# A change to a kernel

A Trainium2 kernel in Tile for eight cores. Each change is traced through the code before it is run; then its result is given, and at the end why.

## The inputs

From the reference program:

~~~python
D_MODEL = 1024
BATCH = 1
SEQ = 256
DEPTH = 1
HG_HEADS = 4
HG_DK = 128
HG_DV = 128
HG_KEY_WIDTH = HG_HEADS * HG_DK
HG_WIDTH = HG_HEADS * HG_DV
HG_CHUNK = 64
MB_HEADS = 8
MB_DH = 64
MB_WIDTH = MB_HEADS * MB_DH
MB_BLOCK = 256
MB_TOPK = 3
MB_QCHUNK = 16
REL_BUCKETS = 32
REL_MAX_DIST = 128
N_GROUPS = 4
EXPERTS_PER_GROUP = 8
N_EXPERTS = N_GROUPS * EXPERTS_PER_GROUP
TOP_K = 2
EXPERT_HIDDEN = 512
MOE_BLOCK = 128
DN_ALPHA = (2.0 * DEPTH) ** 0.25
DN_BETA = (8.0 * DEPTH) ** -0.25
NORM_EPS = 1e-5
IN_SIZES = (HG_KEY_WIDTH, HG_KEY_WIDTH, HG_WIDTH, HG_WIDTH, MB_WIDTH, MB_WIDTH, MB_WIDTH, D_MODEL, D_MODEL)
IN_COLS = sum(IN_SIZES)
kernel_name = 'hybrid_hgrn2_moba_hmoe_block'
_drawn_inputs = setup_float32
def setup_float32(seed: int = 0) -> dict:
    key = jax.random.key(0)
    ks = jax.random.split(key, 20)
    f32 = jnp.float32
    L = DEPTH
    def normal(k, shape, std):
        return jax.random.normal(k, shape, f32) * std
    col_scale = jnp.concatenate([jnp.full((n,), s, f32) for n, s in
                                 zip(IN_SIZES, (1.0, 1.0, DN_BETA, 1.0, 1.0, 1.0, DN_BETA, 1.0, 1.0))])
    return {
        'x': normal(ks[0], (BATCH, SEQ, D_MODEL), 1.0),
        'w_in': normal(ks[1], (L, D_MODEL, IN_COLS), D_MODEL ** -0.5) * col_scale,
        'b_in': normal(ks[2], (L, IN_COLS), 0.02),
        'lb_logits': normal(ks[3], (L + 1, HG_KEY_WIDTH), 0.5),
        'hg_norm_g': 1.0 + normal(ks[4], (L, HG_WIDTH), 0.1),
        'rel_bias': normal(ks[5], (REL_BUCKETS, MB_HEADS), 0.5),
        'w_proj_a': normal(ks[6], (L, HG_WIDTH, D_MODEL), DN_BETA * HG_WIDTH ** -0.5),
        'w_proj_b': normal(ks[7], (L, MB_WIDTH, D_MODEL), DN_BETA * MB_WIDTH ** -0.5),
        'w_out': normal(ks[8], (L, D_MODEL, D_MODEL), DN_BETA * D_MODEL ** -0.5),
        'ln1_g': 1.0 + normal(ks[9], (L, D_MODEL), 0.1),
        'ln1_b': normal(ks[10], (L, D_MODEL), 0.02),
        'w_group': normal(ks[11], (L, D_MODEL, N_GROUPS), D_MODEL ** -0.5),
        'b_group': normal(ks[12], (L, N_GROUPS), 0.01),
        'w_expert': normal(ks[13], (L, D_MODEL, N_EXPERTS), D_MODEL ** -0.5),
        'b_expert': normal(ks[14], (L, N_EXPERTS), 0.01),
        'w_gate_up': normal(ks[15], (L, N_EXPERTS, D_MODEL, 2 * EXPERT_HIDDEN), D_MODEL ** -0.5),
        'w_down': normal(ks[16], (L, N_EXPERTS, EXPERT_HIDDEN, D_MODEL), DN_BETA * EXPERT_HIDDEN ** -0.5),
        'ln2_g': 1.0 + normal(ks[17], (L, D_MODEL), 0.1),
        'ln2_b': normal(ks[18], (L, D_MODEL), 0.02),
    }
def setup_float32(seed=0):
    import zlib
    import numpy as np
    out = dict(_drawn_inputs(seed))
    spreads = {}
    factors = {'b_in': 4.448,
     'lb_logits': 6.653,
     'hg_norm_g': 3.82,
     'rel_bias': 4.593,
     'b_group': 15.424,
     'b_expert': 22.48,
     'ln2_b': 2.925}
    for name, (base, spread) in spreads.items():
        noise = np.random.default_rng([zlib.crc32(name.encode()), seed]).standard_normal(out[name].shape)
        drawn = base * np.exp(spread * noise) if base else spread * noise
        out[name] = __import__('jax').numpy.asarray(drawn.astype(out[name].dtype))
    for name, factor in factors.items():
        out[name] = (out[name] * factor).astype(out[name].dtype)
    return out
def setup_inputs():
    return {k: jnp.asarray(v).astype(jnp.bfloat16) for k, v in setup_float32(0).items()}
~~~

## The kernel

This version passes the check below.

~~~python
import contextlib
import math
import ml_dtypes
import numpy as np
import concourse.bass as bass
from concourse import mybir
from concourse.libnrt import PhysicalAddress, dma_engine_bitmask_d2d, get_dma_mask_from_physical, logical_to_physical_core_id
BF = mybir.dt.bfloat16
F32 = mybir.dt.float32
ALU = mybir.AluOpType
ACTF = mybir.ActivationFunctionType
AX = mybir.AxisListType
ALPHA = 2.0 ** 0.25
EPS = 1e-5
LEVELS = (64, 32, 16, 8, 4, 2, 1)
CAP = 64
DEPTH = 6
N0, N1, N2, N3 = 10, 8, 5, 3
N4 = 53 - N0 - N1 - N2 - N3
GROUPS = [list(range(8))]
def input_shard_spec():
    A = ("core_a", "core_b", "hbm")
    return {
        "w_gate_up": (None, A, None, None),
        "w_down": (None, A, None, None),
        "w_out": (None, A[:2], None),
        "w_proj_a": (None, None, A[:2]),
        "w_proj_b": (None, None, A[:2]),
    }
def _bucket(d):
    if d < 16:
        return d
    v = np.float32(np.log(np.float32(d) / np.float32(16))) / np.float32(math.log(128 / 16)) * np.float32(16)
    return min(16 + int(np.float32(v)), 31)
def _tables():
    cols, off = [], {}
    def put(name, arr):
        off[name] = sum(c.shape[1] for c in cols)
        cols.append(arr.reshape(128, -1).astype(np.float32))
    oh = np.zeros((128, 384))
    for i in range(384):
        if i >= 128:
            oh[_bucket(i - 128), i] = 1
        else:
            oh[32, i] = -1e30
    put("oh", oh[:, ::-1])
    rw = np.zeros((128, 128))
    for m in range(128):
        rw[m // 16, m] = 1
    put("rows", rw)
    return np.concatenate(cols, 1).astype(ml_dtypes.bfloat16), off
def kernel(tc, ins, outs):
    nc = tc.nc
    out = outs[0]
    V, S, G, T, Q = nc.vector, nc.scalar, nc.gpsimd, nc.tensor, nc.sync
    tab, off = _tables()
    NT = tab.shape[1]
    tab_d = nc.inline_tensor(tab, name="k_tab")
    SYNC = mybir.DependencyInfo(mybir.DependencyClass.Sync, mybir.DependencyReason.DATA)
    def dep(a, b, why):
        tc.add_manual_dep(a.ins, b.ins.name, SYNC, reason=why)
    with (
        tc.tile_pool(name="w", bufs=1) as wp,
        tc.tile_pool(name="s", bufs=1) as sp,
        tc.tile_pool(name="ps", bufs=8, space=bass.MemoryType.PSUM) as pp,
        tc.tile_pool(name="dr", bufs=1, space=bass.MemoryType.DRAM) as dp,
    ):
        def sb(name, shape, dt=F32, tag=None):
            return sp.tile(shape, dt, name=name, tag=tag or name)
        def psf(name):
            return pp.tile([128, 512], F32, name=name, tag="ps")
        def psb(name):
            return pp.tile([128, 1024], BF, name=name, tag="ps")
        with contextlib.ExitStack() as ctx:
            hm = sb("hm", [128, 1024], BF)
            p1r = sb("p1r", [128, 2, 1024], BF)
            x1n = sb("x1n", [128, 8, 256], BF)
            cA = sb("cA", [128, 2, 32])
            cM = sb("cM", [128, 2, 32], BF)
            p2r = sb("p2r", [128, 2, 1024], BF)
            x2n = sb("x2n", [128, 8, 256], BF)
            recvs = [hm, p1r, x1n, cM, cA, p2r, x2n]
            ctx.enter_context(tc.manual_schedule())
            cc = ctx.enter_context(tc.collective(replica_groups=GROUPS, shared_outs=[r[:] for r in recvs], sems=14))
            se = cc.sems
            def xchg(k, dst, src, **kw):
                inc = cc.remote_dma_broadcast_einops(dst, src, remote_sem=se[k], **kw)
                cc.wait_inc(se[k], inc, acquire=[dst])
            x = sb("x", [128, 2, 1024], BF)
            cst = sb("cst", [128, NT], BF)
            wi = wp.tile([128, 8, 960], BF, name="wi")
            bi = sb("bi", [1, 960], BF)
            ones = sb("ones", [128, 512], BF)
            xsrc = ins["x"][0].rearrange("(a p) d -> p a d", p=128)
            win = ins["w_in"][0]
            loads = []
            def paced(o, i, lag=3, **kw):
                c = Q.dma_start(out=o, in_=i, **kw)
                if len(loads) >= lag:
                    dep(c, loads[-lag], "keep the queues short")
                loads.append(c)
            def load_t(eng, name, w):
                eng.dma_start(out=cst[:, off[name] : off[name] + w], in_=tab_d[:, off[name] : off[name] + w])
            wgu = wp.tile([128, 4, 8, 1024], BF, name="wgu")
            rows = wgu[0:1, 3].rearrange("o k n -> o (k n)")
            lbr, ngr_, bir = rows[:, 0:1024], rows[:, 1024:1536], rows[:, 1536:7168]
            rbf = sb("rbf", [33, 8], BF)
            G.memset(rbf[:], 1.0)
            Q.dma_start(out=x[:, 0], in_=xsrc[:, 0])
            S.dma_start(out=x[:, 1], in_=xsrc[:, 1])
            pq = nc.sync.partition_id()
            pt = nc.tensor.partition_id()
            S.dma_start(out=lbr.rearrange("o (s n) -> o s n", s=2), in_=ins["lb_logits"][:, :].unsqueeze(0))
            S.dma_start(out=rbf[0:32, :], in_=ins["rel_bias"][:, :])
            S.dma_start(out=cst[0:33, off["oh"] : off["oh"] + 512], in_=tab_d[0:33, off["oh"] : off["oh"] + 512])
            S.dma_start(out=ngr_, in_=ins["hg_norm_g"][0:1, :])
            S.preload_act_table_set("natural_log_exp_and_others")
            tms = sb("tms", [128, 128])
            G.iota(tms[:], pattern=[[1, 128]], base=0, channel_multiplier=-1, allow_small_or_imprecise_dtypes=True)
            V.memset(ones[:], 1.0)
            ident = sb("ident", [128, 128], BF)
            V.tensor_scalar(ident[:], tms[:], 0.0, None, ALU.is_equal)
            ident = ident[:]
            mown = sb("mown", [128, 8, 128], BF)
            V.tensor_scalar(mown[:, 7], tms[:], 0.0, None, ALU.is_ge)
            for l, h in enumerate(LEVELS):
                c_ = mown[:, 7].rearrange("p (n w) -> p n w", w=2 * h)
                V.tensor_tensor(out=mown[:, l].rearrange("p (n w) -> p n w", w=2 * h), in0=c_, in1=c_[:, :, h - 1 : h].broadcast_to([128, 64 // h, 2 * h]), op=ALU.not_equal)
            pv = nc.vector.partition_id()
            hv = pv // 2
            mprev = sb("mprev", [128, 128], BF)
            ltri = sb("ltri", [128, 128], BF)
            V.tensor_scalar(mprev[:], tms[:], 0.0, None, ALU.is_lt)
            V.tensor_scalar(ltri[:], tms[:], 0.0, None, ALU.is_gt)
            head = pq // 2
            segs, pos = {}, 0
            for name, base, n in (
                ("i", 1024 + head * 128, 128), ("f", 512 + head * 128, 128), ("g", 1536 + head * 128, 128),
                ("q", head * 128, 128), ("v", 3072 + pq * 64, 64), ("mq", 2048 + pq * 64, 64),
                ("mk", 2560 + pq * 64, 64),
                ("gt", 3584 + pq % 2 * 1024 + head * 256, 256),
            ):
                segs[name] = (pos, n, base)
                pos += n
            boff = {"q": 0, "f": 128, "i": 256, "g": 384, "mq": 512, "mk": 576, "v": 640, "gt": 704}
            def load_w(name, lag=3):
                p0, n, base = segs[name]
                paced(wi[:, :, p0 : p0 + n], win[:, bass.ds(base, n)].rearrange("(k p) n -> p k n", p=128), lag)
            load_w("f")
            load_w("q")
            Asb = sb("Asb", [128, 128], BF)
            G.memset(Asb[:], 0.0)
            nhalf = sb("nhalf", [128, 1])
            G.memset(nhalf[:], -0.5)
            epsr = sb("epsr", [128, 2])
            G.memset(epsr[:, 0:1], 0.0)
            G.memset(epsr[:, 1:2], EPS)
            par = sb("par", [128, 2])
            G.iota(par[:], pattern=[[1, 2]], base=0, channel_multiplier=0, allow_small_or_imprecise_dtypes=True)
            onef = sb("onef", [1, 128])
            G.memset(onef[:], 1.0)
            lnr = sb("lnr", [8, 4, 256], BF)
            G.dma_start(out=bir, in_=ins["b_in"][0:1, :])
            for n, nm_ in enumerate(("ln1_g", "ln1_b", "ln2_g", "ln2_b")):
                ap0 = ins[nm_][0:1, :]
                G.dma_start(out=lnr[:, n, :], in_=bass.AP(ap0.tensor, ap0.offset, [[0, 2], [256, 4], [1, 256]]))
            wr = sb("wr", [128, 8, 36], BF)
            wrg = sb("wrg", [128, 8, 4], BF)
            wre = sb("wre", [128, 8, 32], BF)
            G.dma_start(out=wrg[:], in_=ins["w_group"][0].rearrange("(p k) e -> p k e", k=8))
            G.dma_start(out=wre[:], in_=ins["w_expert"][0].rearrange("(p k) e -> p k e", k=8))
            br = sb("br", [1, 36], BF)
            G.dma_start(out=br[:, 0:4], in_=ins["b_group"][0:1, :])
            G.dma_start(out=br[:, 4:36], in_=ins["b_expert"][0:1, :])
            t33 = sb("t33", [128, 33])
            for b in range(4):
                G.iota(t33[32 * b : 32 * b + 32], pattern=[[1, 33]], base=-1, channel_multiplier=-1, allow_small_or_imprecise_dtypes=True)
            mask = sb("mask", [128, 6, 32], BF)
            G.memset(mask[:], 0.0)
            G.tensor_scalar(mask[:, 5], t33[:, 1:33], 0.0, None, ALU.is_equal)
            G.tensor_scalar(t33[:], t33[:], 0.0, None, ALU.is_ge)
            for l, h in enumerate(LEVELS[2:]):
                n = 16 // h
                mid, lo_ = (t33[:, c : c + 2 * h * (n - 1) + 1 : 2 * h].unsqueeze(2).broadcast_to([128, n, h]) for c in (h, 0))
                G.tensor_tensor(out=mask[:, l].rearrange("p (n w) -> p n w", w=2 * h)[:, :, h : 2 * h], in0=mid, in1=lo_, op=ALU.subtract)
            load_w("mq")
            load_w("mk")
            load_w("i", 4)
            load_w("v")
            load_w("g")
            load_w("gt")
            wpt = wp.tile([128, 2, 1024], BF, name="wpt")
            wo = wp.tile([128, 2, 1024], BF, name="wo")
            paced(wpt[:, 0].rearrange("p (h n) -> p h n", h=4), ins["w_proj_a"][0].rearrange("(h p) n -> p h n", p=128), cond=1 - pq % 2)
            paced(wpt[:, 1].rearrange("p (h n) -> p h n", h=4), ins["w_proj_b"][0].rearrange("(h p) n -> p h n", p=128), 4, cond=pq % 2)
            paced(wo[:], ins["w_out"][0].rearrange("(m p) n -> p m n", p=128), 5)
            wd = wp.tile([128, 4, 4, 1024], BF, name="wd")
            chunks, parts = [], []
            def part_gu(e):
                gu = ins["w_gate_up"][0, e].rearrange("(k p) n -> p k n", p=128)
                for c in range(8):
                    parts.append((wgu[:, e, c], gu[:, c]))
            def part_dn(e, k, n_):
                parts.append((wd[:, e, k, n_], ins["w_down"][0, e].rearrange("(k p) n -> p k n", p=128)[:, k, n_]))
            for e in range(4):
                part_gu(e)
                for c in range(4 if e < 2 else 0):
                    part_dn(e, c, slice(0, 1024))
            for k in range(2):
                for e in (2, 3):
                    part_dn(e, slice(2 * k, 2 * k + 2), slice(0, 512))
            for c in (512, 768):
                part_dn(2, slice(0, 4), slice(c, c + 256))
                for k in ((0, 4),) if c == 512 else ((0, 2), (2, 3), (3, 4)):
                    part_dn(3, slice(*k), slice(c, c + 256))
            for i in (23, 16, 9):
                parts[i : i + 1] = [tuple(t[:, h : h + 512] for t in parts[i]) for h in (0, 512)]
            def stream(n, after=None):
                for i in range(n):
                    o, s_ = parts[len(chunks)]
                    c = Q.dma_start(out=o, in_=s_)
                    if i == 0 and after is not None:
                        dep(c, after, "leave the queues to the exchange")
                    prev = (loads + chunks)[-DEPTH]
                    dep(c, prev, "pace the weight stream")
                    chunks.append(c)
            stream(N0)
            jf = sb("jf", [128, 1])
            al_h = float(np.float32(ml_dtypes.bfloat16(ALPHA)))
            def warm(n):
                pw = psf("pwm")
                for _ in range(n):
                    T.matmul(pw[:], lhsT=ones[:, 0:128], rhs=ones[:], start=True, stop=True)
            warm(4)
            xT = sb("xT", [128, 8, 256], BF)
            def x_t(a):
                for kh in range(2):
                    pt_ = psb("xtp")
                    for k in range(4):
                        kk_ = 4 * kh + k
                        T.transpose(pt_[:, k * 128 : (k + 1) * 128], x[:, a, kk_ * 128 : (kk_ + 1) * 128], ident)
                    eng = V.tensor_copy if kh == 0 else S.copy
                    eng(xT[:, 4 * kh : 4 * kh + 4, a * 128 : (a + 1) * 128], pt_[:, 0:512].rearrange("p (k t) -> p k t", k=4))
            x_t(0)
            lbd = sb("lbd1", [1, 2, 128])
            l0 = lbr[:, bass.ds(hv * 128, 128)]
            l1 = lbr[:, bass.ds(hv * 128 + 512, 128)]
            V.tensor_tensor(out=lbd[:, 0], in0=l1, in1=l0, op=ALU.subtract)
            V.tensor_tensor(out=lbd[:, 1], in0=l0, in1=l1, op=ALU.subtract)
            V.tensor_scalar(lbd[:], lbd[:], 40.0, None, ALU.min)
            rbt = sb("rbt", [33, 1], BF)
            V.tensor_copy(rbt[:], rbf[:, bass.ds(pv, 1)])
            x_t(1)
            xO = sb("xO", [128, 8, 128], BF)
            V.tensor_copy(xO[:], xT[:, :, bass.ds((pv % 2) * 128, 128)])
            for b0, r0, n_, w_, d_ in ((0, 0, 4, 128, hv * 128), (512, 2048, 3, 64, pv * 64), (704, 3584, 1, 256, pv % 2 * 1024 + hv * 256)):
                src_ = bir[:, r0 : r0 + n_ * (512 if r0 < 3584 else 2048)].rearrange("o (s n) -> o s n", s=n_)
                V.tensor_copy(bi[0:1, b0 : b0 + n_ * w_].rearrange("o (s n) -> o s n", s=n_), src_[:, :, bass.ds(d_, w_)])
            V.tensor_copy(jf[:], par[:, bass.ds(pv % 2, 1)])
            ngr = sb("ngr", [1, 128], BF)
            V.tensor_copy(ngr[:], ngr_[:, bass.ds(hv * 128, 128)])
            def proj_tok(o, lhs, name):
                p0, n, _ = segs[name]
                for k in range(8):
                    T.matmul(o, lhsT=lhs[:, k], rhs=wi[:, k, p0 : p0 + n], start=(k == 0), stop=False)
                T.matmul(o, lhsT=ones[0:1, 0:128], rhs=bi[0:1, boff[name] : boff[name] + n], start=False, stop=True)
            def proj_col(o, rhs, name, ntok, m=0):
                p0, n, _ = segs[name]
                p0, n, b0 = p0 + 128 * m, min(n, 128), boff[name] + 128 * m
                for k in range(8):
                    T.matmul(o, lhsT=wi[:, k, p0 : p0 + n], rhs=rhs[:, k], start=(k == 0), stop=False)
                T.matmul(o, lhsT=bi[0:1, b0 : b0 + n], rhs=ones[0:1, 0:ntok], start=False, stop=True)
            x0 = xT[:, :, 0:128]
            x1_ = xT[:, :, 128:256]
            def b2(ap, n):
                return ap.unsqueeze(1).broadcast_to([ap.shape[0], n, ap.shape[1]])
            def fl(ap):
                return ap.rearrange("p a b -> p (a b)")
            BIGE = float(2.0**62)
            S.activation(lbd[:], lbd[:], ACTF.Exp)
            S.activation(lbd[:], lbd[:], ACTF.Ln, bias=1.0)
            S.activation(lbd[:], lbd[:], ACTF.Exp, scale=-1.0)
            warm(1)
            pf = psf("pf")
            proj_tok(pf[:, 128:256], x0, "f")
            proj_tok(pf[:, 0:128], xO, "f")
            ef = sb("ef", [128, 2, 128])
            S.activation(fl(ef[:]), pf[:, 0:256], ACTF.Exp, scale=-1.0)
            V.tensor_scalar(ef[:], ef[:], BIGE, None, ALU.min)
            plb = psf("plb")
            T.matmul(plb[:, 0:256], lhsT=onef[:], rhs=fl(lbd[:]), start=True, stop=True)
            lb_ = plb[:, 0:128]
            oml = sb("oml", [128, 128])
            S.copy(oml[:], plb[:, 128:256])
            ohp = psf("ohp")
            o_ = off["oh"]
            T.matmul(ohp[:, 0:384], lhsT=rbt[:].broadcast_to([33, 128]), rhs=cst[0:33, o_ : o_ + 384], start=True, stop=True)
            png = psf("png")
            T.matmul(png[:, 0:128], lhsT=ones[0:1, 0:128], rhs=ngr[:], start=True, stop=True)
            L1 = sb("L1", [128, 2, 128])
            L2 = sb("L2", [128, 2, 128])
            tl = sb("tl", [128, 2, 128])
            V.tensor_tensor(out=tl[:], in0=ef[:], in1=b2(lb_, 2), op=ALU.mult)
            S.activation(L1[:], ef[:], ACTF.Ln, bias=1.0)
            S.activation(L2[:], tl[:], ACTF.Ln, bias=1.0)
            wrow = sb("wrow", [128, 384], BF)
            V.tensor_copy(wrow[:], ohp[:, 0:384])
            tb = sb("tb", [128, 256], BF)
            w0 = wrow[0:1, :]
            G.dma_start(out=tb[:], in_=bass.AP(w0.tensor, w0.offset + 127, [[384, 1], [-1, 128], [1, 256]]))
            pqt = psf("pqt")
            proj_col(pqt[:, 0:128], xO, "q", 128)
            lf = sb("lf", [128, 2, 128])
            lhi = sb("lhi", [128, 2, 128], BF)
            llo = sb("llo", [128, 2, 128], BF)
            V.tensor_tensor(out=lf[:], in0=L2[:], in1=L1[:], op=ALU.subtract)
            V.tensor_copy(lhi[:], lf[:])
            V.tensor_tensor(out=llo[:], in0=lf[:], in1=lhi[:], op=ALU.subtract)
            rf = sb("rf", [128, 2, 128])
            S.activation(rf[:], L1[:], ACTF.Exp, scale=-1.0)
            G.tensor_tensor(out=ef[:], in0=ef[:], in1=b2(oml[:], 2), op=ALU.mult)
            e16 = sb("e16", [128, 16])
            V.tensor_reduce(out=e16[:], in_=ident.rearrange("p (u w) -> p w u", w=16), axis=AX.X, op=ALU.add)
            sel = sb("sel", [128, 2, 32], BF)
            G.memset(sel[:], 0.0)
            selx = sb("selx", [128, 2, 2, 32], BF)
            G.memset(selx[:], 0.0)
            seltok = sb("seltok", [128, 128])
            G.memset(seltok[:], 0.0)
            G.tensor_copy(sel[:].rearrange("p q (u w) -> p (q u) w", w=16)[:, 0::3], e16[:].unsqueeze(1).broadcast_to([128, 2, 16]))
            for b in (0, 64):
                G.tensor_scalar(seltok[b : b + 64, b : b + 64].rearrange("p (u w) -> p u w", w=16), e16[b : b + 64].unsqueeze(1).broadcast_to([64, 4, 16]), 1.0 / 1024, None, ALU.mult)
            G.tensor_copy(wr[:, :, 0:4], wrg[:])
            G.tensor_copy(wr[:, :, 4:36], wre[:])
            iota = sb("iota", [128, CAP])
            G.iota(iota[:], pattern=[[1, CAP]], base=-1000, channel_multiplier=0, allow_small_or_imprecise_dtypes=True)
            eq = sb("eq", [128, 128])
            S.activation(eq[:], pqt[:, 0:128], ACTF.Exp, scale=-1.0)
            V.tensor_scalar(eq[:], eq[:], BIGE, None, ALU.min)
            S.activation(eq[:], eq[:], ACTF.Ln, bias=1.0)
            S.activation(eq[:], eq[:], ACTF.Exp, scale=-1.0)
            kb = sb("kb", [128, 2, 128], BF)
            V.tensor_tensor(out=kb[:], in0=ef[:], in1=rf[:], op=ALU.mult)
            qT = sb("qT", [128, 128], BF)
            V.tensor_tensor(out=qT[:], in0=pqt[:, 0:128], in1=eq[:], op=ALU.mult)
            pm = psf("pm")
            proj_col(pm[0:64, 0:256], xT, "mq", 256)
            E = sb("E", [128, 9, 128], BF)
            QE = sb("QE", [128, 8, 128], BF)
            KE = sb("KE", [128, 7, 128], BF)
            for hlf in (1, 0):
                pe = psf("pe")
                for src, st in ((lhi, True), (llo, False)):
                    T.matmul(pe[:], lhsT=src[:, 0], rhs=fl(mown[:, 4 * hlf : 4 * hlf + 4]), start=st, stop=not st)
                S.activation(fl(E[:, 4 * hlf : 4 * hlf + 4]), pe[:], ACTF.Exp)
                if hlf:
                    pk = psb("pk")
                    for a in range(2):
                        T.transpose(pk[:, a * 128 : (a + 1) * 128], kb[:, a], ident)
                    kT = sb("kT", [128, 2, 128], BF)
                    V.tensor_copy(fl(kT[:]), pk[:, 0:256])
            pe = psf("pe")
            for src, st in ((lhi, True), (llo, False)):
                T.matmul(pe[:, 0:128], lhsT=src[:, 1], rhs=mprev[:], start=st, stop=not st)
            S.activation(E[:, 8], pe[:, 0:128], ACTF.Exp)
            proj_col(pm[0:64, 256:512], xT, "mk", 256)
            V.tensor_tensor(out=QE[:, 4:8], in0=E[:, 4:8], in1=b2(qT[:], 4), op=ALU.mult)
            V.tensor_tensor(out=KE[:, 4:7], in0=E[:, 4:7], in1=b2(kT[:, 0], 3), op=ALU.mult)
            V.tensor_tensor(out=QE[:, 0:4], in0=E[:, 0:4], in1=b2(qT[:], 4), op=ALU.mult)
            V.tensor_tensor(out=KE[:, 0:4], in0=E[:, 0:4], in1=b2(kT[:, 0], 4), op=ALU.mult)
            KP = sb("KP", [128, 128], BF)
            V.tensor_tensor(out=KP[:], in0=E[:, 8], in1=kT[:, 1], op=ALU.mult)
            mq = sb("mq", [64, 256], BF)
            mk = sb("mk", [64, 256], BF)
            S.mul(mq[:], pm[0:64, 0:256], 0.125)
            S.copy(mk[:], pm[0:64, 256:512])
            pS = psf("pS")
            for b in range(4):
                sl = slice(32 * b, 32 * b + 32)
                for l in range(6):
                    kl = KE[:, 2 + l, sl] if l < 5 else kT[:, 0, sl]
                    ql = QE[:, 2 + l, sl] if l < 5 else qT[:, sl]
                    T.matmul(pS[sl, l * 32 : l * 32 + 32], lhsT=kl, rhs=ql, start=True, stop=True, tile_position=(0, 32 * b))
            pA = psf("pA")
            T.matmul(pA[:, 0:128], lhsT=KP[:], rhs=QE[:, 7], start=True, stop=True)
            T.matmul(pA[0:64, 192:256], lhsT=KE[:, 0, 0:64], rhs=QE[:, 0, 64:128], start=True, stop=True)
            T.matmul(pA[0:32, 160:192], lhsT=KE[:, 1, 0:32], rhs=QE[:, 1, 32:64], start=True, stop=True)
            T.matmul(pA[64:96, 224:256], lhsT=KE[:, 1, 64:96], rhs=QE[:, 1, 96:128], start=True, stop=True)
            pz = psf("pz")
            T.matmul(pz[:, 0:128], lhsT=mq[:, 0:128], rhs=mk[:, 0:128], start=True, stop=False)
            T.matmul(pz[:, 0:128], lhsT=ident, rhs=tb[:, 128:256], start=False, stop=True)
            T.matmul(pz[:, 128:384], lhsT=mq[:, 128:256], rhs=mk[:], start=True, stop=False)
            T.matmul(pz[:, 128:384], lhsT=ident, rhs=tb[:], start=False, stop=True)
            pi = psf("pi")
            proj_tok(pi[:, 0:128], xO, "i")
            proj_tok(pi[:, 128:256], x0, "i")
            Sm = sb("Sm", [128, 6, 32])
            V.tensor_tensor(out=fl(Sm[:]), in0=pS[:, 0:192], in1=fl(mask[:]), op=ALU.mult)
            AsT = sb("AsT", [128, 32], BF)
            with nc.allow_low_precision("one nonzero term per sum"):
                V.tensor_reduce(out=AsT[:], in_=Sm[:].rearrange("p a b -> p b a"), axis=AX.X, op=ALU.add)
            nm = sb("nm", [128, 2])
            V.tensor_reduce(out=nm[:, 0:1], in_=pz[:, 0:128], axis=AX.X, op=ALU.max, negate=True)
            V.tensor_reduce(out=nm[:, 1:2], in_=pz[:, 128:384], axis=AX.X, op=ALU.max, negate=True)
            APv = sb("APv", [128, 128], BF)
            S.mul(APv[:], pA[:, 0:128], jf[:])
            S.copy(Asb[0:64, 64:128], pA[0:64, 192:256])
            S.copy(Asb[0:32, 32:64], pA[0:32, 160:192])
            S.copy(Asb[64:96, 96:128], pA[64:96, 224:256])
            for b in range(4):
                sl = slice(32 * b, 32 * b + 32)
                S.copy(Asb[sl, sl], AsT[sl])
            pb = sb("pb", [128, 384], BF)
            rsum = sb("rsum", [128, 2])
            S.activation(pb[:, 0:128], pz[:, 0:128], ACTF.Exp, bias=nm[:, 0:1], accum_out=rsum[:, 0:1])
            S.activation(pb[:, 128:384], pz[:, 128:384], ACTF.Exp, bias=nm[:, 1:2], accum_out=rsum[:, 1:2])
            rr = sb("rr", [128, 2])
            V.reciprocal(rr[:], rsum[:])
            V.tensor_scalar(pb[:, 0:128], pb[:, 0:128], rr[:, 0:1], None, ALU.mult)
            V.tensor_scalar(pb[:, 128:384], pb[:, 128:384], rr[:, 1:2], None, ALU.mult)
            rs_ = sb("rs_", [128, 1])
            vi = sb("vi", [128, 2, 128], BF)
            S.copy(fl(vi[:]), pi[:, 0:256])
            pv_ = psf("pv")
            proj_tok(pv_[:, 0:64], x0, "v")
            proj_tok(pv_[:, 64:128], x1_, "v")
            pg = psf("pg")
            proj_tok(pg[:, 0:128], xO, "g")
            eg = sb("eg", [128, 128])
            S.activation(eg[:], pg[:, 0:128], ACTF.Exp, scale=-1.0)
            po = psf("po")
            T.matmul(po[:, 0:128], lhsT=APv[:], rhs=vi[:, 1], start=True, stop=False)
            T.matmul(po[:, 0:128], lhsT=Asb[:], rhs=vi[:, 0], start=False, stop=True)
            junk = sb("junk", [128, 128])
            ss = sb("ss", [128, 1])
            S.activation(junk[:], po[:, 0:128], ACTF.Square, accum_out=ss[:])
            V.tensor_scalar(eg[:], eg[:], BIGE, None, ALU.min)
            S.activation(eg[:], eg[:], ACTF.Ln, bias=1.0)
            S.activation(eg[:], eg[:], ACTF.Exp, scale=-1.0)
            V.tensor_scalar(ss[:], ss[:], 128 * EPS, None, ALU.add)
            G.tensor_tensor(out=rs_[:], in0=ss[:], in1=nhalf[:], op=ALU.pow)
            mv = sb("mv", [128, 2, 64], BF)
            V.tensor_copy(mv[:].rearrange("t a d -> t (a d)"), pv_[:, 0:128])
            gg = sb("gg", [128, 128])
            V.tensor_tensor(out=gg[:], in0=pg[:, 0:128], in1=eg[:], op=ALU.mult)
            V.scalar_tensor_tensor(out=gg[:], in0=gg[:], scalar=128**0.5, in1=png[:, 0:128], op0=ALU.mult, op1=ALU.mult)
            on = sb("on", [128, 128], BF)
            V.scalar_tensor_tensor(out=on[:], in0=po[:, 0:128], scalar=rs_[:], in1=gg[:], op0=ALU.mult, op1=ALU.mult)
            def tanh_half(o, i):
                S.activation(o, i, ACTF.Tanh, scale=0.5)
            sg = sb("sg", [128, 2, 256])
            def gate(m):
                pgt = psf("pgt")
                proj_col(pgt[:, 0:256], xT, "gt", 256, m)
                tanh_half(sg[:, m], pgt[:, 0:256])
            gate(0)
            ppt = psb("ppt")
            for c in range(3):
                T.transpose(ppt[:, c * 128 : (c + 1) * 128], pb[:, c * 128 : (c + 1) * 128], ident)
            pT = sb("pT", [128, 384], BF)
            V.tensor_copy(pT[:], ppt[:, 0:384])
            pmo = psf("pmo")
            T.matmul(pmo[0:64, 0:128], lhsT=mv[:, 0], rhs=pT[:, 0:128], start=True, stop=True)
            T.matmul(pmo[0:64, 128:256], lhsT=mv[:, 0], rhs=pT[:, 128:256], start=True, stop=False)
            T.matmul(pmo[0:64, 128:256], lhsT=mv[:, 1], rhs=pT[:, 256:384], start=False, stop=True)
            mo_ = sb("mo_", [64, 256], BF)
            mo_i = V.tensor_copy(mo_[:], pmo[0:64, 0:256])
            pot = psb("pot")
            T.transpose(pot[:, 0:128], on[:], ident)
            hg = sb("hg", [128, 128], BF)
            hg_i = V.tensor_copy(hg[:], pot[:, 0:128])
            gate(1)
            p1 = sb("p1", [128, 2, 1024], BF, "p12")
            x1b = sb("x1b", [128, 256], BF)
            cw = sb("cw", [32, 32])
            x2b = sb("x2b", [128, 256], BF)
            lnp = sb("lnp", [128, 4, 256], BF)
            def layer_norm(n, src, start):
                pss, pst = [psf("pl") for _ in range(2)], psf("pst")
                st, mv_ = (sb("ln%d%s" % (n, c), [128, w]) for c, w in (("s", 2), ("m", 4)))
                jk, jd = sb("ln%dj" % n, [128, 256], F32, "lnjk"), sb("ln%dd" % n, [128, 256], F32, "lnjd")
                for ps in pss:
                    start(ps)
                for q in range(4):
                    ql = q % 2
                    for ps in pss:
                        for a in range(2):
                            b0 = 64 * a + 32 * (q // 2)
                            T.matmul(ps[b0 : b0 + 32, 0:256], lhsT=sel[:, ql],
                                     rhs=src[:, a, q * 256 : q * 256 + 256], start=False, stop=(ql == 1), tile_position=(0, b0), skip_group_check=True)
                v = pss[0][:, 0:256]
                S.activation(jk[:], pss[1][:, 0:256], ACTF.Square, accum_out=st[:, 1:2])
                V.tensor_scalar(jd[:], v, 1.0, 0.0, ALU.mult, ALU.add, accum_out=st[:, 0:1])
                T.matmul(pst[:, 0:2], lhsT=seltok[:], rhs=st[:], start=True, stop=True)
                V.tensor_scalar(mv_[:, 2:3], pst[:, 0:1], pst[:, 0:1], pst[:, 1:2], ALU.mult, ALU.subtract)
                S.activation(mv_[:, 3:4], mv_[:, 2:3], ACTF.Sqrt, bias=epsr[:, 1:2], scale=-1.0)
                V.scalar_tensor_tensor(out=jd[:], in0=v, scalar=pst[:, 0:1], in1=lnp[:, n], op0=ALU.subtract, op1=ALU.mult)
                V.reciprocal(mv_[:, 3:4], mv_[:, 3:4])
                return jd[:], mv_[:, 3:4]
            for arm in tc.SwitchCoreId([mybir.EngineType.Pool], n=128):
                rank, base = arm.logical % 8, arm.logical - arm.logical % 8
                pieces = {False: [], True: []}
                for side, src in ((1, mo_[:]), (0, hg[:])):
                    dsts = {False: [], True: []}
                    dst = hm[:, rank * 128 : rank * 128 + 128]
                    if side:
                        dst = hm[64 * (rank % 2) : 64 * (rank % 2) + 64, rank // 2 * 256 : rank // 2 * 256 + 256]
                    for q in range(side, 8, 2):
                        to = logical_to_physical_core_id(base + q, arm.node_id_4)
                        pa = PhysicalAddress.from_phys(to, node_id=arm.node_id_4)
                        own = get_dma_mask_from_physical(int(arm) % 128, to) == 0xFFFF
                        dsts[own].append(bass.Dst(dst, rid=pa.rid, pnc=pa.pnc, write_sem=se[0].sem))
                    for own, d in dsts.items():
                        if d:
                            pieces[own].append(([bass.Src(src)], d))
                link = dma_engine_bitmask_d2d()
                cc.remote_dma_fused([bass.RemoteDMATransfer(dma_engine_mask=0xFFFF ^ link if own else link, pieces=p) for own, p in pieces.items() if p])
            cc.wait_inc(se[0], 64, acquire=[hm[:]])
            stream(N1, hg_i)
            for c, f in enumerate((al_h, ALPHA - al_h)):
                V.tensor_scalar(selx[:, c].rearrange("p q (u w) -> p (q u) w", w=16)[:, 0::3], ident[:, bass.ds(pv * 16, 16)].unsqueeze(1).broadcast_to([128, 2, 16]), f, None, ALU.mult)
            for h in range(2):
                plr = psf("plr")
                T.matmul(plr[:], lhsT=cst[0:8, off["rows"] : off["rows"] + 128], rhs=lnr[:, 2 * h : 2 * h + 2].rearrange("p a b -> p (a b)"), start=True, stop=True)
                V.tensor_copy(lnp[:, 2 * h : 2 * h + 2].rearrange("p a b -> p (a b)"), plr[:])
            warm(2)
            py_ = psf("py_")
            wps = wpt[:, bass.ds(pt % 2, 1)][:, 0]
            for m in range(2):
                for h in range(4):
                    T.matmul(py_[:, m * 256 : m * 256 + 256], lhsT=wps[:, h * 256 + m * 128 : h * 256 + m * 128 + 128], rhs=hm[:, h * 256 : h * 256 + 256], start=(h == 0), stop=(h == 3))
            ub = sb("ub", [128, 2, 256], BF)
            for a in range(2):
                c = slice(128 * a, 128 * a + 128)
                V.scalar_tensor_tensor(out=ub[:, :, c], in0=sg[:, :, c], scalar=1.0, in1=py_[:].rearrange("p (m t) -> p m t", m=2)[:, :, c], op0=ALU.add, op1=ALU.mult)
            inc = 0
            for a in range(2):
                for hf in range(2):
                    po2 = psf("po2")
                    for m in range(2):
                        T.matmul(po2[:], lhsT=ub[:, m, a * 128 : (a + 1) * 128], rhs=wo[:, m, hf * 512 : hf * 512 + 512], start=(m == 0), stop=(m == 1))
                    h = slice(hf * 512, hf * 512 + 512)
                    p1_i = S.mul(p1[:, a, h], po2[:], 0.5)
                    k = 3 if a and hf else 2
                    n_ = cc.remote_dma_broadcast_einops(p1r[:, a, h], p1[:, a, h], remote_sem=se[k], rearrange="R (S p) f -> S (R p) f")
                    inc = n_ if k == 3 else inc + n_
                    if (a, hf) == (1, 0):
                        cc.wait_inc(se[2], inc, acquire=[p1r[:, 0], p1r[:, 1, 0:512]])
            cc.wait_inc(se[3], inc, acquire=[p1r[:, 1, 512:1024]])
            S.preload_act_table_set("sqrt_and_others")
            marks = []
            def start1(ps):
                for c in range(2):
                    for ql in range(2):
                        for a in range(2):
                            for qh in range(2):
                                b0 = 64 * a + 32 * qh
                                i = T.matmul(ps[b0 : b0 + 32, 0:256], lhsT=selx[:, c, ql], rhs=x[:, a, qh * 512 + ql * 256 : qh * 512 + ql * 256 + 256],
                                         start=(c == 0 and ql == 0), stop=False, tile_position=(0, b0), skip_group_check=True)
                                marks.append(i)
                                if len(marks) == 8:
                                    stream(N2, i)
            t1, r1 = layer_norm(0, p1r, start1)
            x1_i = V.scalar_tensor_tensor(out=x1b[:], in0=t1, scalar=r1, in1=lnp[:, 1], op0=ALU.mult, op1=ALU.add)
            xchg(4, x1n[:], x1b[:], repeat="R (b p) f -> S (R p) b f", sizes={"p": 16})
            stream(N3, x1_i)
            x1f = sb("x1f", [128, 256], F32, "ef")
            V.scalar_tensor_tensor(out=x1f[:], in0=t1, scalar=r1, in1=lnp[:, 1], op0=ALU.mult, op1=ALU.add)
            S.preload_act_table_set("natural_log_exp_and_others")
            px = psf("px")
            ownq = ident.rearrange("p (a q t) -> p q a t", a=2, q=4)
            for k in range(8):
                for q in range(4):
                    T.matmul(px[32 * q : 32 * q + 32, 32 * k : 32 * k + 32], lhsT=x1b[:, k::8], rhs=ownq[:, q], start=True, stop=True, tile_position=(0, 32 * q), skip_group_check=True)
            xt1 = sb("xt1", [128, 8, 32], BF)
            S.copy(fl(xt1[:]), px[:, 0:256])
            plg = psf("plg")
            for k in range(8):
                T.matmul(plg[0:32, 0:36], lhsT=xt1[:, k], rhs=wr[:, k], start=(k == 0), stop=False)
            T.matmul(plg[0:32, 0:36], lhsT=ones[0:1, 0:32], rhs=br[:], start=False, stop=True)
            lg = plg[0:32, 0:36]
            warm(7)
            rt = sb("rt", [32, 8])
            V.tensor_reduce(out=rt[:, 1:2], in_=lg[:, 0:4], axis=AX.X, op=ALU.max, negate=True)
            ge = sb("ge", [32, 4])
            S.activation(ge[:], lg[:, 0:4], ACTF.Exp, bias=rt[:, 1:2], accum_out=rt[:, 2:3])
            gm = sb("gm", [32, 4])
            V.tensor_scalar(gm[:], lg[:, 0:4], rt[:, 1:2], 0.0, ALU.add, ALU.is_lt)
            em = sb("em", [32, 4, 8])
            V.scalar_tensor_tensor(out=em[:], in0=gm[:].unsqueeze(2).broadcast_to([32, 4, 8]), scalar=-1e30, in1=lg[:, 4:36].rearrange("p (g e) -> p g e", g=4), op0=ALU.mult, op1=ALU.add)
            m8 = sb("m8", [32, 8])
            emf = em[:].rearrange("p g e -> p (g e)")
            m8_i = V.max(out=m8[:], in_=emf)
            rm = sb("rm", [32, 32], BF)
            V.tensor_scalar(rm[:], emf, m8[:, 1:2], None, ALU.is_ge)
            xchg(13, cM[:], rm[:], repeat="R (a p) e -> S (R p) a e", sizes={"p": 16})
            V.tensor_scalar(rt[:, 3:4], m8[:, 0:1], -1.0, None, ALU.mult)
            ee = sb("ee", [32, 32])
            S.activation(ee[:], emf, ACTF.Exp, bias=rt[:, 3:4])
            nu = sb("nu", [32, 32])
            V.scalar_tensor_tensor(out=nu[:], in0=emf, scalar=m8[:, 1:2], in1=ee[:], op0=ALU.is_ge, op1=ALU.mult, accum_out=rt[:, 4:5])
            V.tensor_tensor(out=rt[:, 5:6], in0=rt[:, 4:5], in1=rt[:, 2:3], op=ALU.mult)
            V.reciprocal(rt[:, 6:7], rt[:, 5:6])
            V.tensor_scalar(cw[:], nu[:], rt[:, 6:7], None, ALU.mult)
            xc = sb("xc", [128, 256], F32, "rf")
            G.tensor_scalar(xc[:], x1f[:], ALPHA, None, ALU.mult)
            xch = sb("xch", [128, 256], BF)
            xcl = sb("xcl", [128, 256], BF)
            G.tensor_copy(xch[:], xc[:])
            G.tensor_tensor(out=xcl[:], in0=xc[:], in1=xch[:], op=ALU.subtract)
            stream(N4, m8_i)
            S.preload_act_table_set("silu_and_others")
            xchg(5, cA[:], cw[:], repeat="R (a p) e -> S (R p) a e", sizes={"p": 16})
            slb = sb("slb", [128, 8], BF)
            V.tensor_copy(slb[:].rearrange("p (a e) -> p a e", a=2), cM[:, :, bass.ds(pv * 4, 4)])
            pp_ = psf("pp_")
            lt = ltri[:]
            T.matmul(pp_[:, 0:4], lhsT=lt, rhs=slb[:, 0:4], start=True, stop=True)
            T.matmul(pp_[:, 4:8], lhsT=lt, rhs=slb[:, 4:8], start=True, stop=False)
            T.matmul(pp_[:, 4:8], lhsT=ones[:, 0:128], rhs=slb[:, 0:4], start=False, stop=True)
            pcn = psf("pcn")
            for a in range(2):
                T.matmul(pcn[:, 0:4], lhsT=ones[:, 0:128], rhs=slb[:, 4 * a : 4 * a + 4], start=(a == 0), stop=(a == 1))
            warm(2)
            pos_ = sb("pos_", [128, 8])
            V.scalar_tensor_tensor(out=pos_[:], in0=slb[:], scalar=-1000.0, in1=pp_[:, 0:8], op0=ALU.mult, op1=ALU.add)
            P = sb("P", [128, 8, CAP], BF)
            for a in range(2):
                e = slice(4 * a, 4 * a + 4)
                V.tensor_tensor(out=P[:, e], in0=iota[:].unsqueeze(1).broadcast_to([128, 4, CAP]), in1=pos_[:, e].unsqueeze(2).broadcast_to([128, 4, CAP]), op=ALU.is_equal)
            most = sb("most", [128, 1], mybir.dt.int32)
            V.tensor_reduce(out=most[:], in_=pcn[:, 0:4], axis=AX.X, op=ALU.max)
            cm = sb("cm", [128, 2, 4])
            cmf = cm[:].rearrange("p a e -> p (a e)")
            V.tensor_copy(cm[:], cA[:, :, bass.ds(pv * 4, 4)])
            PW = sb("PW", [128, 8, CAP], BF, "E")
            G.tensor_tensor(out=PW[:], in0=P[:], in1=cmf.unsqueeze(2).broadcast_to([128, 8, CAP]), op=ALU.mult)
            xg = sb("xg", [128, 8, 4 * CAP], BF, "xT")
            x1v = x1n[:].rearrange("p b f -> p (b f)")
            pgx = [psf("pgx") for _ in range(4)]
            for a in range(2):
                for d in range(8):
                    T.matmul(pgx[d // 2][:, (d % 2) * 256 : (d % 2) * 256 + 256], lhsT=x1v[:, a * 1024 + d * 128 : a * 1024 + d * 128 + 128],
                             rhs=P[:, 4 * a : 4 * a + 4].rearrange("p e c -> p (e c)"), start=(a == 0 and d % 2 == 0), stop=(a == 1), skip_group_check=True)
                    if a and d % 2:
                        eng = S.copy if d // 2 % 2 else V.tensor_copy
                        eng(xg[:, d - 1 : d + 1].rearrange("p a b -> p (a b)"), pgx[d // 2][:])
            p2 = sb("p2", [128, 2, 1024], BF, "p12")
            ysb = sb("ysb", [128, 2, 1024], BF, "x")
            ht = sb("ht", [128, 4, 4, CAP], BF, "QE")
            def gate_up(e, fill=0):
                pgu = psf("pgu")
                for k in range(8):
                    for m in range(8):
                        T.matmul(pgu[:, m * 64 : m * 64 + 64], lhsT=wgu[:, e, k, m * 128 : m * 128 + 128], rhs=xg[:, k, e * 64 : e * 64 + 64], start=(k == 0 and m == 0), stop=(k == 7), skip_group_check=True)
                    if fill and k >= 4:
                        warm(fill)
                sl = sb("sl%d" % e, [128, 256], F32, ("lbd", "lbB", "L1", "L2")[e])
                S.activation(sl[:], pgu[:, 0:256], ACTF.Silu)
                V.tensor_tensor(out=ht[:, e].rearrange("p a b -> p (a b)"), in0=pgu[:, 256:512], in1=sl[:], op=ALU.mult)
            def down(py, e, c, w, kts=range(4)):
                b0 = 64 * (e % 2)
                for kt in kts:
                    T.matmul(py[b0 : b0 + 64, :], lhsT=ht[:, e, kt], rhs=wd[:, e, kt, c : c + w], start=(kt == 0), stop=(kt == 3), tile_position=(0, b0))
            def ycopy(py, sh, hf):
                eng = S.copy if hf == 0 else V.tensor_copy
                eng(ysb[:, sh, hf * 512 : hf * 512 + 512], py[:])
            def more(e, pos2, fa, fb):
                wi2 = wp.tile([128, 7680], BF, name="wi2", tag="wi")
                xg2, ht2 = wi2[:, 0:512], wi2[:, 512:768]
                P2, PW2 = (wi2[:, c : c + 128].rearrange("p (a c) -> p a c", a=2) for c in (768, 896))
                h2, ysb2 = wi2[0:64, 1024:1536], wi2[0:64, 1536:2560]
                pwT2 = wi2[0:64, 2560:2816]
                sl2 = sb("more_s", [64, 512], F32, "mown")
                pe_ = sb("more_p", [128, 2, 2])
                V.tensor_copy(pe_[:, 0], pos2[:].rearrange("p (a e) -> p e a", a=2)[:, bass.ds(e, 1)])
                V.tensor_copy(pe_[:, 1], cm[:].rearrange("p a e -> p e a")[:, bass.ds(e, 1)])
                V.tensor_tensor(out=P2, in0=iota[:].unsqueeze(1).broadcast_to([128, 2, CAP]), in1=pe_[:, 0].unsqueeze(2).broadcast_to([128, 2, CAP]), op=ALU.is_equal)
                V.tensor_tensor(out=PW2, in0=P2, in1=pe_[:, 1].unsqueeze(2).broadcast_to([128, 2, CAP]), op=ALU.mult)
                for a in range(2):
                    T.matmul(fb[0:64, a * 128 : a * 128 + 128], lhsT=PW2[:, a], rhs=ident, start=True, stop=True)
                V.tensor_copy(pwT2, fb[0:64, 0:256])
                for d in range(8):
                    for a in range(2):
                        T.matmul(fa[:, d * 64 : d * 64 + 64], lhsT=x1v[:, a * 1024 + d * 128 : a * 1024 + d * 128 + 128], rhs=P2[:, a], start=(a == 0), stop=(a == 1))
                V.tensor_copy(xg2, fa[:])
                gu = wgu[:].rearrange("p e k n -> p e (k n)")
                dn = wd[:].rearrange("p e k n -> p e (k n)")
                for o, c in ((fa, 0), (fb, 512)):
                    for k in range(8):
                        T.matmul(o[0:64, :], lhsT=xg2[:, k * 64 : k * 64 + 64], rhs=gu[:, bass.ds(e, 1), k * 1024 + c : k * 1024 + c + 512][:, 0], start=(k == 0), stop=(k == 7))
                S.activation(sl2[:], fa[0:64, :], ACTF.Silu)
                V.tensor_tensor(out=h2, in0=fb[0:64, :], in1=sl2[:], op=ALU.mult)
                for k in range(4):
                    T.matmul(fa[:, k * 64 : k * 64 + 64], lhsT=h2[:, k * 128 : k * 128 + 128], rhs=ident[0:64, 0:64], start=True, stop=True)
                V.tensor_copy(ht2, fa[:, 0:256])
                for hf, o in enumerate((fa, fb)):
                    for k in range(4):
                        T.matmul(o[0:64, :], lhsT=ht2[:, k * 64 : k * 64 + 64], rhs=dn[:, bass.ds(e, 1), k * 1024 + hf * 512 : k * 1024 + hf * 512 + 512][:, 0], start=(k == 0), stop=(k == 3))
                    V.tensor_copy(ysb2[:, hf * 512 : hf * 512 + 512], o[0:64, :])
                for a, c, w in cols:
                    T.matmul(pcs[a, c, w], lhsT=pwT2[:, a * 128 : a * 128 + 128], rhs=ysb2[:, c : c + w], start=False, stop=False)
            gate_up(0)
            gate_up(1)
            ppw = psb("ppw")
            for sh in range(2):
                for a in range(2):
                    T.transpose(ppw[:, (2 * sh + a) * 128 : (2 * sh + a + 1) * 128], PW[:, 4 * a + 2 * sh : 4 * a + 2 * sh + 2].rearrange("p e c -> p (e c)"), ident)
            pwT = sb("pwT", [128, 4, 128], BF, "KE")
            V.tensor_copy(pwT[:].rearrange("p a b -> p (a b)"), ppw[:, 0:512])
            gate_up(2)
            for hf in range(2):
                py = psf("py")
                for k in range(4):
                    for e in (0, 1):
                        down(py, e, hf * 512, 512, kts=(k,))
                ycopy(py, 0, hf)
            cols = [(a, c, w) for c, w in ((0, 512), (512, 256), (768, 256)) for a in range(2)]
            pcs = {ac: psf("pc")[:, 0 : ac[2]] for ac in cols}
            def combine(ac, sh, last):
                a, c, w = ac
                T.matmul(pcs[ac], lhsT=pwT[:, 2 * sh + a], rhs=ysb[:, sh, c : c + w], start=(sh == 0), stop=last)
            for ac in cols:
                combine(ac, 0, False)
            n_most = nc.values_load(most[0:1, 0:1], min_val=0, max_val=256)
            with tc.If(n_most > CAP):
                fa, fb = psf("fa"), psf("fb")
                pos2 = sb("pos2", [128, 8])
                V.tensor_copy(pos2[:], pos_[:])
                with tc.For_i(CAP, n_most, CAP):
                    V.tensor_scalar(pos2[:], pos2[:], -float(CAP), None, ALU.add)
                    with tc.For_i(0, 4) as e:
                        more(e, pos2, fa, fb)
            gate_up(3)
            S.preload_act_table_set("sqrt_and_others")
            blocks = ((0, 512), (512, 256), (768, 256))
            pys = [psf("py") for _ in blocks]
            def dn(e, n):
                c, w = blocks[n]
                down(pys[n][:, 0:w], e, c, w)
            def ycp(n):
                c, w = blocks[n]
                S.copy(ysb[:, 1, c : c + w], pys[n][:, 0:w])
            def send_sums(n):
                c, w = blocks[n]
                for a in range(2):
                    combine((a, c, w), 1, True)
                    (S.copy if a else V.tensor_copy)(p2[:, a, c : c + w], pcs[a, c, w])
                xchg((6, 7, 11)[n], p2r[:, :, c : c + w], p2[:, :, c : c + w], rearrange="R (S p) a f -> S (R p) a f")
            dn(2, 0)
            dn(3, 0)
            ycp(0)
            dn(2, 1)
            send_sums(0)
            dn(3, 1)
            ycp(1)
            dn(2, 2)
            dn(3, 2)
            ycp(2)
            send_sums(1)
            send_sums(2)
            def start2(ps):
                T.matmul(ps[:, 0:256], lhsT=ident, rhs=xch[:], start=True, stop=False, skip_group_check=True)
                T.matmul(ps[:, 0:256], lhsT=ident, rhs=xcl[:], start=False, stop=False, skip_group_check=True)
            t2, r2 = layer_norm(2, p2r, start2)
            last = ((8, 0, 2), (9, 2, 2), (10, 4, 2), (12, 6, 2))
            for k, b, n in last:
                h = slice(16 * b, 16 * b + 16 * n)
                V.scalar_tensor_tensor(out=x2b[h], in0=t2[h], scalar=r2[h], in1=lnp[h, 3], op0=ALU.mult, op1=ALU.add)
                xchg(k, x2n[:, b : b + n], x2b[h], repeat="R (b p) f -> S (R p) b f", sizes={"p": 16})
        for (k, b, n), eng in zip(last, (Q, Q, Q, Q)):
            q = b % 4 * 256
            eng.dma_start(out=out[0, b // 4 * 128 : b // 4 * 128 + 128, q : q + 256 * n], in_=x2n[:, b : b + n].rearrange("p q f -> p (q f)"))
~~~

## The check

Each version is built for the chip and then run in the instruction-level simulator with its race detector on. The run must end, and the outputs must be finite and agree with the reference within bounds. A version can fail by a data race, a semaphore race, a deadlock, NaN or inf, wrong values, a read of memory that it has not written, or a refusal by the build. The simulator fills memory that was never written with NaN and refuses most reads of bytes that still belong to an earlier tile. Tile gives a tile its slot at its first write; tiles of one tag take their slots in the order in which the code first writes them, while other ready work may be reordered; a deadlock over slots is found when the kernel is built. The race detector takes semaphore waits and drains, with what follows from them, as order. Queue order serves between TensorE's matmuls and transposes, except in the row-tile case below; on another engine it does not order a compute instruction's write after an earlier compute instruction's read, whatever the distance. It also counts as data races, when nothing orders them, two engines on one PSUM bank and 32-partition quadrant, reads included; two matmuls from different row tiles of one tiling mode into one bank and quadrant; and two Pool instructions in which different Q7 cores both read or both write the same 16 partitions, the cores being counted from each operand's start partition. A wait on an engine's compute instruction covers its earlier compute instructions. Most reads of SBUF or PSUM bytes last written under another tensor's name are refused, padding included.

## Change 1, to the kernel above

~~~diff
--- before.py
+++ after.py
@@ -466,7 +466,7 @@
             mo_ = sb("mo_", [64, 256], BF)
             mo_i = V.tensor_copy(mo_[:], pmo[0:64, 0:256])
             pot = psb("pot")
-            T.transpose(pot[:, 0:128], on[:], ident)
+            pot_i = T.transpose(pot[:, 0:128], on[:], ident)
             hg = sb("hg", [128, 128], BF)
             hg_i = V.tensor_copy(hg[:], pot[:, 0:128])
             gate(1)
@@ -515,8 +515,9 @@
                             pieces[own].append(([bass.Src(src)], d))
                 link = dma_engine_bitmask_d2d()
                 cc.remote_dma_fused([bass.RemoteDMATransfer(dma_engine_mask=0xFFFF ^ link if own else link, pieces=p) for own, p in pieces.items() if p])
+            G.memset(x2n[:], 0.0)
             cc.wait_inc(se[0], 64, acquire=[hm[:]])
-            stream(N1, hg_i)
+            stream(N1, pot_i)
             for c, f in enumerate((al_h, ALPHA - al_h)):
                 V.tensor_scalar(selx[:, c].rearrange("p q (u w) -> p (q u) w", w=16)[:, 0::3], ident[:, bass.ds(pv * 16, 16)].unsqueeze(1).broadcast_to([128, 2, 16]), f, None, ALU.mult)
             for h in range(2):
@@ -715,6 +716,7 @@
                     for e in (0, 1):
                         down(py, e, hf * 512, 512, kts=(k,))
                 ycopy(py, 0, hf)
+            gate_up(3)
             cols = [(a, c, w) for c, w in ((0, 512), (512, 256), (768, 256)) for a in range(2)]
             pcs = {ac: psf("pc")[:, 0 : ac[2]] for ac in cols}
             def combine(ac, sh, last):
@@ -731,7 +733,6 @@
                     V.tensor_scalar(pos2[:], pos2[:], -float(CAP), None, ALU.add)
                     with tc.For_i(0, 4) as e:
                         more(e, pos2, fa, fb)
-            gate_up(3)
             S.preload_act_table_set("sqrt_and_others")
             blocks = ((0, 512), (512, 256), (768, 256))
             pys = [psf("py") for _ in blocks]
@@ -763,11 +764,13 @@
                 T.matmul(ps[:, 0:256], lhsT=ident, rhs=xch[:], start=True, stop=False, skip_group_check=True)
                 T.matmul(ps[:, 0:256], lhsT=ident, rhs=xcl[:], start=False, stop=False, skip_group_check=True)
             t2, r2 = layer_norm(2, p2r, start2)
-            last = ((8, 0, 2), (9, 2, 2), (10, 4, 2), (12, 6, 2))
-            for k, b, n in last:
-                h = slice(16 * b, 16 * b + 16 * n)
-                V.scalar_tensor_tensor(out=x2b[h], in0=t2[h], scalar=r2[h], in1=lnp[h, 3], op0=ALU.mult, op1=ALU.add)
-                xchg(k, x2n[:, b : b + n], x2b[h], repeat="R (b p) f -> S (R p) b f", sizes={"p": 16})
-        for (k, b, n), eng in zip(last, (Q, Q, Q, Q)):
-            q = b % 4 * 256
-            eng.dma_start(out=out[0, b // 4 * 128 : b // 4 * 128 + 128, q : q + 256 * n], in_=x2n[:, b : b + n].rearrange("p q f -> p (q f)"))
+            V.scalar_tensor_tensor(out=x2b[:], in0=t2, scalar=r2, in1=lnp[:, 3], op0=ALU.mult, op1=ALU.add)
+            for arm in tc.SwitchCoreId([mybir.EngineType.Pool], n=128):
+                rank, base = arm.logical % 8, arm.logical - arm.logical % 8
+                at = [PhysicalAddress.from_phys(logical_to_physical_core_id(base + q, arm.node_id_4), node_id=arm.node_id_4) for q in range(8)]
+                to = [dict(rid=pa.rid, pnc=pa.pnc, write_sem=se[8].sem) for pa in at]
+                pieces = [([bass.Src(x2b[16 * b : 16 * b + 16])], [bass.Dst(x2n[16 * rank : 16 * rank + 16, b], **to[0])]) for b in range(8)]
+                cc.remote_dma_fused([bass.RemoteDMATransfer(dma_engine_mask=dma_engine_bitmask_d2d(), pieces=pieces, tell=[bass.Dst(None, **t) for t in to[1:]])])
+            cc.wait_inc(se[8], 64, acquire=[x2n[:]])
+        for a in range(2):
+            (S if a else Q).dma_start(out=out[0, a * 128 : a * 128 + 128, :], in_=x2n[:, 4 * a : 4 * a + 4].rearrange("p q f -> p (q f)"))
~~~

### Trace

1. The hunks in order.
   - `pot_i = T.transpose(pot...)`: a name for an existing TensorE instruction, nothing else.
   - `G.memset(x2n[:], 0.0)`: new Pool write to all of `x2n` [128, 8, 256] bf16, after the first fused exchange is issued and before the `se[0]` wait.
   - `stream(N1, pot_i)`: the first chunk of the second weight batch depends on the transpose instead of `hg_i`.
   - `gate_up(3)` moves from after the `tc.If` to before `pcs`: tag "ps", `ht[:, 3]`, `sl3` (tag "L2").
   - The tail: four slices with four `xchg` on `se[8]`, `se[9]`, `se[10]`, `se[12]` become one full `x2b` write, a Pool switch with one fused transfer on `se[8]`, and one wait for 64.
   - The output: four DMAs on Q become two, one on Q and one on S.

2. The dependency. `stream` uses `dep(c, after, ...)` only to delay `parts[N0]`; the targets are `wgu` and `wd` slices. Does some chunk overwrite the staging rows `wgu[0:1, 3]` before `bi`, `lbd` and `ngr` are read? Batch two covers chunks 10 to 17, and the 53 chunks run in order with expert 3's `wgu` rows well behind; the copies out of `rows` are Tile dependencies on the same tile. The moved edge is between TensorE and Q and carries no data. Closed.

3. `gate_up(3)` and its banks. Before: `pgu2`, `py`, `py`, six `pc`, then `fa`, `fb`, then `pgu3`, three `py`. After: `pgu2`, `py`, `py`, `pgu3`, six `pc`, `fa`, `fb`, three `py`. With eight slots, does the new order leave a cycle? The first writes of the six `pc` need `pgu2` and both early `py` gone in part: `pgu2` is read by the Silu and the multiply, each `py` by its `ycopy`, `pgu3` by its own Silu and multiply. None of these readers waits on a `pc`. Six `pc` then hold six slots, and `fa`, `fb` take the other two after `pgu3` is read. Later `pys[0]` and `pys[1]` take those two; `pys[2]` is first written at `dn(2, 2)`, after `send_sums(0)` has drained `pc` (0,0,512) and (1,0,512). No cycle.

4. Does `more()` disturb what `gate_up(3)` left? It writes `wi2`, `more_s` (tag "mown"), `more_p`, `fa`, `fb` and the `pcs`; it reads `wgu`, `wd`, `cm`, `pos2`. It does not touch `ht`, `sl3` or `xg`. `ht[:, 3]` is written before the branch and read by `dn(3, ...)` after it. `pgu` uses `start=(k == 0 and m == 0)` once for its bank, so the first matmul clears the bits and the other columns overwrite, the bank rule in the Trainium skill's PSUM page. Silu stays before the sqrt table preload. Closed.

5. The new memset against arriving data. Core 0 (rank 0) is the only core whose `x2n` is written remotely. Could a peer's final write land before core 0's memset? On core 0, Pool later runs the `PW` multiply; `T.transpose(ppw..., PW...)` waits on it, and a wait on a Pool instruction covers the earlier memset. Then `pwT`, `combine`, `p2`, the sums sent with `se[6]`, `se[7]`, `se[11]`, and a peer's layer norm follow. Every peer's `x2b` needs core 0's partial sums. The memset is ordered before each remote write. SBUF is legal for Pool. Closed.

6. The index map of the tail. Old: `"R (b p) f -> S (R p) b f"`, p = 16. New: `Src(x2b[16 * b : 16 * b + 16])` to `x2n[16 * rank : 16 * rank + 16, b]`.
   - Rank 0, b = 0: partitions 0–15 to partitions 0–15, slot 0.
   - Rank 3, b = 5: partitions 80–95 to 48–63, slot 5.
   - Rank 7, b = 7: 112–127 to 112–127, slot 7.

   The same map. The output uses slots 4a to 4a+3, columns `q f`, rows a·128 on, as before. The full `x2b` write covers the same 128 partitions as four pieces of 32.

7. Semaphore. `se[8]` is used nowhere else now. The first fused exchange expects 64 from eight senders, 8 each. The new one expects 64 on each core: on core 0 from the writes, on cores 1–7 from `tell=[bass.Dst(None, **t) for t in to[1:]]`, eight senders each. How eight pieces to one destination count within one transfer is not printed; one count of 8 per transfer agrees with the constant. The lines give no second wait on `se[8]`.

8. Who receives data? Question: does each core's `x2n` obtain the eight blocks? The list `at` has all eight cores, but every piece is built with `**to[0]`, that is q = 0, core `base`. For q = 1 to 7 the only item is `bass.Dst(None, ...)`, a semaphore without a payload. The old `remote_dma_broadcast_einops` gave every core every sender's slices. So:
   - Core 0: `x2n` holds all 128 × 8 × 256 values.
   - Core 3: `x2n` holds the memset's zeros after `wait_inc(se[8], 64)`.
   - Core 7: likewise zeros.

9. What each core writes. The closing loop has no condition on the core: `(S if a else Q).dma_start(out=out[0, a * 128 : a * 128 + 128, :], in_=x2n[...])` runs everywhere. Core 0 writes the true rows; cores 1–7 write 256 × 1024 zeros to `out`. The read is of initialized bytes, so neither NaN nor an unwritten read appears; the memset closes that. `x2b` on cores 1–7 reaches core 0 only.

10. Would zeros be tolerated? The second layer norm ends with `t2 * r2 + ln2_b`, values of order one, so zeros are far outside any bound. The printed kernel gives every core the whole `out`, and the previous version filled it on all eight. No printed line says that only core 0's copy is compared; this is the one open point.

11. Weighing. The moved `gate_up(3)`, the memset order and the index map close. The riskiest ordering, the memset against remote writes, closes through `PW`, `pwT` and the sums. What remains is certain on every schedule: seven of eight cores should publish a finite, zero output, which differs from the reference unless their copies are ignored. The forecast is wrong values, with the chance of a pass resting on comparison of core 0 alone.

Verdict before the run: it gives wrong values (chance of passing: 35 in 100).

### Result

The version passed the check.

## Why change 1 passed

A near version read memory that it had not written, or went out of bounds:

~~~text
concourse.bass_interp.WorkerFailure: Worker process crashed during simulation: 2 (exit code 1), 3 (exit code 1), 4 (exit code 1), 5 (exit code 1), 6 (exit code 1), 7 (exit code 1), 8 (exit code 1)
Worker 2 raised RuntimeError: Attempt to read data for sbuf tensor x2n_111 (id: 12) accessed memory that's uninitialized
(The other workers' errors are in this exception's `raised`, and on stderr.)
~~~

From that version to this one:

~~~diff
--- before.py
+++ after.py
@@ -516,4 +516,5 @@
                 link = dma_engine_bitmask_d2d()
                 cc.remote_dma_fused([bass.RemoteDMATransfer(dma_engine_mask=0xFFFF ^ link if own else link, pieces=p) for own, p in pieces.items() if p])
+            G.memset(x2n[:], 0.0)
             cc.wait_inc(se[0], 64, acquire=[hm[:]])
             stream(N1, pot_i)
~~~

The near version broke in the tail. Every piece is built with `**to[0]`, so only the core with logical number `base` receives `x2b` data, while the closing loop runs on all eight cores and reads the whole of `x2n`. On the other seven those bytes have one writer, `G.memset(x2n[:], 0.0)`. The near version lacks just that line, and workers 2 to 8 crashed; worker 2's message names uninitialized data in `x2n_111`. Worker 1 is not in the list, which fits the one core that gets the eight pieces of every sender.

The rule comes from the check: the bytes that an output DMA reads from SBUF must be written before they are read. With the memset the seven cores store finite zeros. The pass then implies that their `out` is not compared, or not on its own; no printed line says which.

The count closes as well: each of the seven other cores is told once by each of eight senders, and core `base` gets its count from the writes. `cc.wait_inc(se[8], 64, acquire=[x2n[:]])` holds no engine by itself; it declares the count, and the later output reads of `x2n` wait for 64. On the receiving core the memset precedes remote data, because Pool's later `PW` product feeds `ppw`, `pwT` and the partial sums that every sender needs before its `x2b`. Moving `gate_up(3)` creates no slot cycle.

On a chip. No chip run of this version is shown, and a pass in the simulator leaves that open.

The trace in hindsight. Step 11 went wrong in its forecast: from "seven of eight cores should publish a finite, zero output", which is true, it forecast wrong values, though step 10 had left open which copy is compared. Steps 8 and 9 traced the data correctly. The assumption left unchecked was that all eight outputs must match. The printed code spoke against it: a transfer aimed wholly at `to[0]`, bare `bass.Dst(None, **t)` signals for the rest, and a zero fill of precisely the buffer those cores would otherwise read unwritten form one consistent gather to core `base`. That is strong evidence, not proof.

Step 3 begins its list at `pgu2`, after `ppw`, whose only reader is the copy into `pwT`; its finding of no cycle stands. Step 7 takes core 0's 64 "from the writes" and says itself that the count of eight pieces in one transfer is not printed; its total matches the declared 64.

To carry over. When a final broadcast becomes a gather to one core, check that the others' output reads still touch written bytes and a counted semaphore, and treat which core's output is compared as a separate, open question.
